# A change to a kernel

A Trainium2 kernel in Tile. Each change is traced through the code before it is run; then its result is given, and at the end why.

## The inputs

From the reference program:

~~~python
D_MODEL = 1024
BATCH = 1
SEQ = 1024
DEPTH = 2
DEC_BATCH = 1
DEC_SEQ = 32
PAST_LEN = 512
CHUNK = 64
Q_BLOCK = 128
N_MIXERS = 2
N_SSD = (DEPTH + 1) // 2
N_SB = DEPTH // 2
SSD_EXPAND = 2
D_INNER = SSD_EXPAND * D_MODEL
SSD_HEADDIM = 64
SSD_HEADS = D_INNER // SSD_HEADDIM
SSD_GROUPS = 8
SSD_HPG = SSD_HEADS // SSD_GROUPS
SSD_STATE = 128
SSD_CONV = 4
CONV_DIM = D_INNER + 2 * SSD_GROUPS * SSD_STATE
D_IN_PROJ = 2 * D_INNER + 2 * SSD_GROUPS * SSD_STATE + SSD_HEADS
SB_HEADS = 16
SB_HEADDIM = D_MODEL // SB_HEADS
SB_SCALE = 1.0 / math.sqrt(SB_HEADDIM)
D_FF = 4 * D_MODEL
EPS = 1e-6
kernel_name = 'hybrid_ssd_stickbreaking_stream_step'
_first_inputs = setup_inputs
_narrow_inputs = setup_inputs
~~~

The reference program's inputs, by name, type and shape:

~~~text
x_prompt: float32 [1, 1024, 1024]
x_sample: float32 [1, 32, 1024]
state_ssm: float32 [1, 1, 32, 64, 128]
state_conv: float32 [1, 1, 3, 4096]
cache_k: float32 [1, 1, 512, 16, 64]
cache_v: float32 [1, 1, 512, 16, 64]
norm_mix: float32 [2, 1024]
norm_mlp: float32 [2, 1024]
ssd_in_w: float32 [1, 1024, 6176]
ssd_conv_w: float32 [1, 4, 4096]
ssd_conv_b: float32 [1, 4096]
ssd_dt_bias: float32 [1, 32]
ssd_a_log: float32 [1, 32]
ssd_d: float32 [1, 32]
ssd_norm_w: float32 [1, 2048]
ssd_out_w: float32 [1, 2048, 1024]
sb_qkv_w: float32 [1, 1024, 3072]
sb_q_gain: float32 [1, 64]
sb_k_gain: float32 [1, 64]
sb_out_w: float32 [1, 1024, 1024]
mlp_up: float32 [2, 1024, 4096]
mlp_down: float32 [2, 4096, 1024]
~~~

## The kernel

This version passes the check below. Parts that the changes do not touch are left out, as marked.

~~~python
from contextlib import ExitStack
import concourse.bass as bass
import concourse.tile as tile
from concourse import mybir
from concourse._compat import with_exitstack
F32 = mybir.dt.float32
F32R = mybir.dt.float32r
BF16 = mybir.dt.bfloat16
AF = mybir.ActivationFunctionType
ALU = mybir.AluOpType
PSUM = bass.MemoryType.PSUM
D = 1024
SEQ = 1024
DEC = 32
T = SEQ + DEC
KD = D // 128
NG = 3
GW = T // NG
GRP = [slice(g * GW, (g + 1) * GW) for g in range(NG)]
EPS = 1e-6
PAST = 512
C_ONES = 0
C_BLK = 128
C_ID = 256
C_MASK = 384
C_NMIX = 512
C_NMLP = C_NMIX + 16
C_CW = C_NMLP + 16
C_CB = C_CW + 128
C_SC = C_CB + 32
C_DTB = C_SC + 96
C_AL = C_DTB + 1
C_DS = C_AL + 1
C_NW = C_DS + 16
C_QG = C_NW + 16
# ... lines 36 to 47 stand in the diff
    while j < m:
        side[j]()
        j += 1
def late(make, n):
    box = []
    def go(i):
        if i == 0:
            box.extend(make())
            assert len(box) == n, len(box)
        box[i]()
    return [lambda i=i: go(i) for i in range(n)]
@with_exitstack
def hybrid_step(ctx: ExitStack, tc: tile.TileContext, xt, cst, cbf, w_in, w_out, w_up0, w_dn0, w_qkv, w_o,
                w_up1, w_dn1, ssm0, ck, cv, y_o, pssm_o, sssm_o, conv_o, pk_o, v_o):
    nc = tc.nc
    ve, sc, gp, te = nc.vector, nc.scalar, nc.gpsimd, nc.tensor
    dma = nc.sync.dma_start
    cp = ctx.enter_context(tc.tile_pool(name="cp", bufs=1))
    ap = ctx.enter_context(tc.tile_pool(name="ap", bufs=1))
    wp = ctx.enter_context(tc.tile_pool(name="wp", bufs=2))
    hx = ctx.enter_context(tc.tile_pool(name="hx", bufs=1))
    dp = ctx.enter_context(tc.tile_pool(name="dp", bufs=1, space=bass.MemoryType.DRAM))
    cs = cp.tile([128, NC_COLS], F32, name="cs", tag="cs")
    cb16 = cp.tile([128, 320], BF16, name="cb16", tag="cb16")
    ident = cs[:, C_ID:C_ID + 128]
    ones = cs[:, C_ONES:C_ONES + 128]
    blk = cs[:, C_BLK:C_BLK + 128]
    def col(c, n=1):
        return cs[:, c:c + n]
    rstd = ap.tile([128, T], F32, name="rstd", tag="rstd")
    xg = {}
    def load_w(src, name, split=True):
        if isinstance(src, bass.AP):
            st = wp.tile([128, 1024], F32, name=f"ws_{name}", tag="ws", bufs=2)
            dma(st, src)
            if not split:
                return st
        else:
            st = src
        hi = wp.tile([128, 1024], F32R, name=f"wh_{name}", tag="wh", bufs=3)
        lo = wp.tile([128, 1024], F32R, name=f"wl_{name}", tag="wl", bufs=3)
# ... lines 89 to 95 stand in the diff
            box["w"] = w() if callable(w) else load_w(src, name)
            box["ps"] = [pp.tile([128, 512], F32, name=f"ps_{name}_{g}", tag=tag) for g in range(NG)]
        def kstep(k):
            if k == 0:
                start()
            wh, wl = box["w"]
            xh, xl = xs[k]
            c = k * (1024 // nk) + f0
            for i, (a, b) in enumerate(((wh, xh), (wh, xl), (wl, xh))):
                for g in range(NG):
                    te.matmul(box["ps"][g][:, :GW], a[:, c:c + 128], b[:, GRP[g]],
                              start=(k == 0 and i == 0), stop=(k == nk - 1 and i == 2))
            if k == nk - 1:
                if mid:
                    mid()
                for g in range(NG):
                    evac(g, box["ps"][g][:, :GW])
        def gstep(g, k0):
            if k0 == 0:
                if g == 0:
# ... lines 116 to 131 stand in the diff
            f()
    def xsplit(d, x, gain, name):
        h = ap.tile([128, T], F32R, name=f"xh_{name}", tag=f"xh{d}")
        l = ap.tile([128, T], F32R, name=f"xl_{name}", tag=f"xl{d}")
        if gain is None:
            sc.activation(h, x, AF.Copy)
            ve.tensor_tensor(l, x, h.bitcast(F32), op=ALU.subtract)
        else:
            sc.activation(h, x, AF.Copy, scale=gain)
            ve.scalar_tensor_tensor(l, x, gain, h.bitcast(F32), op0=ALU.mult, op1=ALU.subtract)
        xg[d] = (h, l)
# ... lines 143 to 148 stand in the diff
        ve.scalar_tensor_tensor(q, m, -0.5, q, op0=ALU.mult, op1=ALU.mult)
        ve.scalar_tensor_tensor(out, q, 1.5, out, op0=ALU.add, op1=ALU.mult)
    def colsum(pp, tag, lhs, x, name):
        out = []
        for g in range(NG):
            ps = pp.tile([128, 512], F32, name=f"ss_{name}{g}", tag=tag)
            te.matmul(ps[:, :GW], lhs, x[:, GRP[g]], start=True, stop=True)
            out.append(ps)
        return out
    class Norm:
        def __init__(self, gain_col, tp, name, tag="sq", bufs=2):
            self.tp, self.name, self.gain, self.tag, self.bufs = tp, name, gain_col, tag, bufs
            self.n = 0
        def scratch(self, name):
            return self.tp.tile([128, T], F32, name=f"{name}_{self.name}", tag=self.tag, bufs=self.bufs)
        def add(self, d, x, sq=None, add=None):
            xsplit(d, x, col(self.gain + d), f"{self.name}{d}")
            s = self.scratch(f"sq{d}") if self.n else rstd
            if sq is gp:
                gp.tensor_tensor(s, x, x, op=ALU.mult)
            else:
                sc.activation(s, x, AF.Square)
            if self.n:
                (add or (ve if self.n == KD - 1 else gp)).tensor_tensor(rstd, rstd, s, op=ALU.add)
            self.n += 1
        def finish(self, pp, tag="g"):
            newton(colsum(pp, tag, ones, rstd, self.name), D, rstd, self.scratch("m"), self.scratch("q"))
    def ssd_layer():
# ... lines 177 to 179 left out
        st = ExitStack()
        with st:
            sp = st.enter_context(tc.tile_pool(name="sp", bufs=1))
            qp = st.enter_context(tc.tile_pool(name="qp", bufs=2))
            first = ExitStack()
            pg = first.enter_context(tc.tile_pool(name="p0", bufs=8, space=PSUM))
# ... lines 186 to 190 left out
            nm = Norm(C_NMIX, qp, "n0", tag="cv")
            for d in range(KD):
                x = hx.tile([128, T], F32, name=f"x0_{d}", tag=f"h{d}")
                dma(x, xt[d])
                if d == 0:
                    dma(cs, cst)
                nm.add(d, x, gp if d % 2 else sc, ve)
            dma(cb16, cbf)
# ... lines 199 to 205 left out
            v, dt, u, s, s2, q, acs, rs = (P32(n) for n in ("dtv", "dt", "dtu", "dts", "dts2", "dtq", "acs", "rs"))
            ve.memset(v[:, 256:SW], 0.0)
            def dt_evac(g, ps):
                t0, t1 = g * GW, (g + 1) * GW
                for sg in range(5):
                    lo, hi = max(256 * sg, t0), min(256 * sg + 256, t1, T)
                    if lo < hi:
                        p0, c0 = (32 * sg, lo - 256 * sg) if sg < 4 else (0, lo - 768)
                        ve.tensor_tensor(v[p0:p0 + 32, c0:c0 + hi - lo], ps[96:128, lo - t0:hi - t0],
                                         rstd[96:128, lo:hi], op=ALU.mult)
            def dt_chain():
                na = qp.tile([128, 1], F32, name="na", tag="na", bufs=1)
                sc.activation(na, col(C_AL), AF.Exp)
                sc.activation(v, v, AF.Identity, bias=col(C_DTB))
                sc.activation(u, v, AF.Abs)
                sc.activation(u, u, AF.Exp, scale=-1.0)
# ... lines 222 to 266 left out
            def conv_tile(g, kind):
# ... lines 268 to 272 left out
                def evac(gi, ps):
# ... lines 274 to 286 left out
                    a = qp.tile([128, T + 6], F32, name=f"cv_{g}{kind}", tag="cv", bufs=2)
# ... lines 288 to 298 left out
            def z_tile(g, j):
                fi = 6 * g + 4 + j
                box = {}
                def slot():
                    if g == 7:
                        return hx.tile([128, T], F32, name=f"z_{g}{j}", tag=f"h{j}")
                    return qp.tile([128, T], F32, name=f"z_{g}{j}", tag=f"z{j}", bufs=1)
                def evac(gi, ps):
# ... lines 307 to 311 left out
                        t = qp.tile([128, T + 6], F32, name=f"zt_{g}{j}", tag="cv", bufs=2)
# ... lines 313 to 316 left out
            def scan_thunks(g):
                out = []
                box = {}
                def stage_a(c):
                    w = 128 if c < 8 else 32
                    tk = slice(128 * c, 128 * c + w)
                    B, C, x0, x1 = (slots[g, k] for k in ("B", "C", "x0", "x1"))
                    ab = qp.tile([128, 4, 128], F32, name=f"ab_{g}_{c}", tag="ab", bufs=3)
                    dma(ab[:, :, :w], acs_d[4 * g:4 * g + 4, tk].partition_broadcast(128))
                    A = pa.tile([128, 512], F32, name=f"pa_{g}_{c}", tag="pa", bufs=2)
                    te.matmul(A[0:w, 0:w], B[:, tk], C[:, tk], start=True, stop=True)
                    te.transpose(A[0:w, 128:256], x0[:, tk], ident)
                    te.transpose(A[0:w, 256:384], x1[:, tk], ident)
                    te.transpose(A[0:w, 384:512], B[:, tk], ident)
                    cbm = qp.tile([128, 128], F32, name=f"cbm_{g}_{c}", tag="cbm")
                    ve.tensor_tensor(cbm[0:w, :w], A[0:w, 0:w], cs[0:w, C_MASK:C_MASK + w], op=ALU.mult)
                    L = qp.tile([128, 4, 128], F32, name=f"L_{g}_{c}", tag="L")
                    for h in range(4):
                        ve.tensor_scalar(L[0:w, h, :w], ab[0:w, h, :w], naT[0:w, c, 4 * g + h:4 * g + h + 1], 0.0,
                                         op0=ALU.add, op1=ALU.min)
                    sc.activation(L[0:w, :, :w], L[0:w, :, :w], AF.Exp)
                    ve.tensor_tensor(L[0:w, :, :w], L[0:w, :, :w], cbm[0:w, None, :w].to_broadcast([w, 4, w]), op=ALU.mult)
                    xd = qp.tile([128, 2, 256], F32, name=f"xd_{g}_{c}", tag="xd")
                    xv = A[0:w, 128:384].rearrange("p (h d) -> p h d", d=64)
                    for i, src in enumerate((dtT, ddT)):
                        ve.tensor_tensor(xd[0:w, i, :].rearrange("p (h d) -> p h d", d=64), xv,
                                         src[0:w, c, 4 * g:4 * g + 4, None].to_broadcast([w, 4, 64]), op=ALU.mult)
                    bt = qp.tile([128, 128], F32, name=f"bt_{g}_{c}", tag="bt")
                    sc.activation(bt[0:w, :], A[0:w, 384:512], AF.Copy)
                    if c > 0:
                        sc.activation(ab[:, :, :w], ab[:, :, :w], AF.Exp)
                        gp.tensor_tensor(ab[:, :, :w], ab[:, :, :w],
                                         C[:, None, tk].to_broadcast([128, 4, w]), op=ALU.mult)
                    box[c] = (L, xd, bt, ab)
                def stage_b(c):
                    w = 128 if c < 8 else 32
                    tk = slice(128 * c, 128 * c + w)
                    L, xd, bt, ce = box.pop(c)
                    if c == 8:
                        h = qp.tile([128, 256], F32, name=f"h0_{g}", tag="hst", bufs=3)
                        dma(h, ssm0[g])
                    elif c == 0:
                        h = None
                    else:
                        h = box["h"]
                    Bp = pa.tile([128, 512], F32, name=f"pb_{g}_{c}", tag="pb", bufs=2)
                    te.matmul(Bp[:, 256:512], bt[0:w, :], xd[0:w, 1, :], start=True, stop=True)
                    for hd in range(4):
                        o = Bp[64 * (hd % 2):64 * (hd % 2) + 64, 128 * (hd // 2):128 * (hd // 2) + w]
                        te.matmul(o, xd[0:w, 0, 64 * hd:64 * hd + 64], L[0:w, hd, :w], start=True, stop=(h is None))
                        if h is not None:
                            te.matmul(o, h[:, 64 * hd:64 * hd + 64], ce[:, hd, :w], start=False, stop=True)
                    hn = qp.tile([128, 256], F32, name=f"h_{g}_{c}", tag="hst", bufs=3)
                    if h is None:
                        ve.tensor_copy(hn, Bp[:, 256:512])
                    else:
                        ht = qp.tile([128, 256], F32, name=f"ht_{g}_{c}", tag="ht", bufs=1)
                        gp.tensor_tensor(ht.rearrange("p (h d) -> p h d", d=64), h.rearrange("p (h d) -> p h d", d=64),
                                         een[:, 4 * g:4 * g + 4, c, None].to_broadcast([128, 4, 64]), op=ALU.mult)
                        ve.tensor_tensor(hn, ht, Bp[:, 256:512], op=ALU.add)
                    for j in range(2):
                        x = slots[g, f"x{j}"]
                        ve.scalar_tensor_tensor(x[:, tk], x[:, tk], col(C_DS + 2 * g + j), Bp[:, 128 * j:128 * j + w],
                                                op0=ALU.mult, op1=ALU.add)
                    box["h"] = hn
                    if c == 7:
                        dma(pssm_o[g], hn)
                    if c == 8:
                        dma(sssm_o[g], hn)
                for c in range(9):
                    out.append(lambda c=c: stage_a(c))
                    if c > 0:
                        out.append(lambda c=c: stage_b(c - 1))
                out.append(lambda: stage_b(8))
                return out
            def gate(g):
                ys = [slots[g, f"x{j}"] for j in range(2)]
                box = {}
                def scratch(n):
                    return qp.tile([128, T + 6], F32, name=f"{n}_{g}", tag="cv", bufs=2)[:, :T]
                def a():
                    box["s"] = [scratch(f"gs{j}") for j in range(2)]
                    for j in range(2):
                        gp.tensor_tensor(ys[j], ys[j], slots[g, f"z{j}"], op=ALU.mult)
                        sc.activation(box["s"][j], ys[j], AF.Square)
                    gp.tensor_tensor(box["s"][0], box["s"][0], box["s"][1], op=ALU.add)
                def b():
                    m = qp.tile([128, T], F32, name=f"gm_{g}", tag="gm", bufs=1)
                    newton(colsum(pa, "pb", ones, box["s"][0], f"g{g}"), 256, box["s"][1], m, box["s"][0])
                def c():
                    for j in range(2):
                        ve.scalar_tensor_tensor(ys[j], ys[j], col(C_NW + 2 * g + j), box["s"][1],
                                                op0=ALU.mult, op1=ALU.mult)
                        dma(yn_d[2 * g + j], ys[j])
                return [a, b, c]
            run(gemm(None, [xg[k] for k in range(KD)], pg, dt_evac, "dt", w=lambda: w48, mid=lambda: nm.finish(pg)))
            run(conv_tile(0, "B"))
            run(conv_tile(0, "C"))
            dt_chain()
            run(conv_tile(0, "x0"))
            run(conv_tile(0, "x1"))
            dt_tokens()
            first.close()
            pg = st.enter_context(tc.tile_pool(name="pg", bufs=4, space=PSUM, reuse_waits="tile"))
            pa = st.enter_context(tc.tile_pool(name="pa", bufs=2, space=PSUM, reuse_waits="tile"))
            for g in range(8):
                main, side = [], scan_thunks(g)
                gt = gate(g - 1) if g > 0 else []
                if g > 0:
                    main += z_tile(g - 1, 0) + z_tile(g - 1, 1)
                if g < 7:
                    for k in ("B", "C", "x0", "x1"):
                        main += gt[0:1] + conv_tile(g + 1, k)
# ... lines 430 to 436 stand in the diff
            X = load_x(xt, (2, 3, 4, 5, 0, 1, 6, 7))
            main = []
            for b in range(2):
                main += late(lambda b=b: down_block(w_out[b], load_o(yn_d, b, sp, lambda i: f"pre{i % 2}", 1), X, pg,
# ... lines 441 to 455 stand in the diff
            if j == 0:
                box["w"] = load_w(src[dpair], f"{name}_{dpair}")
            return box["w"]
        for dpair in range(4):
# ... lines 460 to 466 stand in the diff
    def mlp(X, w_up, w_dn, mp, pp, name, done):
        mids = {}
        def up(f):
            def evac(g, ps):
                if g == 0:
                    mids[f] = (mp.tile([128, T], F32R, name=f"mh_{name}{f}", tag="mh", bufs=6),
                               mp.tile([128, T], F32R, name=f"ml_{name}{f}", tag="ml", bufs=6))
                h, l = mids[f]
                v = mp.tile([128, GW], F32, name=f"v_{name}{f}{g}", tag="v", bufs=3)
                ve.scalar_tensor_tensor(v, ps, 0.0, rstd[:, GRP[g]], op0=ALU.max, op1=ALU.mult)
                sc.activation(h[:, GRP[g]], v, AF.Square)
                gp.tensor_tensor(v, v, v, op=ALU.mult)
                ve.tensor_tensor(l[:, GRP[g]], v, h[:, GRP[g]].bitcast(F32), op=ALU.subtract)
            run(gemm(w_up[f], [xg[k] for k in range(KD)], pp, evac, f"u{name}{f}"))
        for f in range(6):
            up(f)
        for b in range(8):
            run(down_block(w_dn[b], [mids[4 * b + i] for i in range(4)], X, pp, f"d{name}{b}",
# ... lines 485 to 559 stand in the diff
                r = slice(64 * h, 64 * h + 64)
# ... lines 561 to 567 stand in the diff
                        te.matmul(z[:, :nn], a[r, qb], b[r, kc], start=(t == 0), stop=(t == 2 and pc < nz - 1))
# ... lines 569 to 645 stand in the diff
        for d in range(KD):
            dma(X[d], src[d])
        return X
    def load_o(src, b, tp, tag, bufs=2, mids=False):
        xs = []
        for i in range(4):
            y = tp.tile([128, T], F32, name=f"yl_{tp.name}{b}{i}", tag=tag(i) if callable(tag) else tag, bufs=bufs)
            dma(y, src[4 * b + i])
            if mids:
                xs.append((tp.tile([128, T], F32R, name=f"yh_{tp.name}{b}{i}", tag="mh", bufs=6),
                           tp.tile([128, T], F32R, name=f"yo_{tp.name}{b}{i}", tag="ml", bufs=6)))
                sc.activation(xs[i][0], y, AF.Copy)
                ve.tensor_tensor(xs[i][1], y, xs[i][0].bitcast(F32), op=ALU.subtract)
            else:
                xsplit(4 * (b % 2) + i, y, None, f"y{b}{i}")
                xs.append(xg[4 * (b % 2) + i])
        return xs
# ... lines 663 to 670 stand in the diff
            run(down_block(w_out[b], load_o(yn_d, b, mp, "sq", mids=b == 3), X, pp, f"o{b}",
                           (lambda d: nm.add(d, X[d])) if b == 3 else None))
        nm.finish(pp)
        def done(d):
            dma(x_d[d], X[d])
            nm2.add(d, X[d])
# ... lines 677 to 685 stand in the diff
        mlp(X, w_up1, w_dn1, mp, pp, "b", lambda d: dma(y_o[d], X[d]))
def _layout(i):
    import ml_dtypes
    import numpy as np
    def tiles(w, kt, fw):
        k, f = w.shape
        a = w.reshape(k // (128 * kt), kt, 128, f // fw, fw).transpose(0, 3, 2, 1, 4)
        return np.ascontiguousarray(a.reshape(k // (128 * kt), f // fw, 128, kt * fw))
    def cols(v):
        return v.reshape(-1, 128).T
    a = {}
    x = np.concatenate([i["x_prompt"][0], i["x_sample"][0]], axis=0)
    a["xt"] = np.ascontiguousarray(x.T).reshape(KD, 128, T)
# ... lines 699 to 706 left out
    c[:, C_CW:C_CW + 128] = i["ssd_conv_w"][0].reshape(4, 32, 128).transpose(2, 1, 0).reshape(128, 128)
    c[:, C_CB:C_CB + 32] = cols(i["ssd_conv_b"])
    c[:, C_SC:C_SC + 96] = i["state_conv"][0, 0].reshape(3, 32, 128).transpose(2, 1, 0).reshape(128, 96)
# ... lines 710 to 713 left out
    c[:, C_QG] = np.tile(i["sb_q_gain"][0], 2)
    c[:, C_KG] = np.tile(i["sb_k_gain"][0], 2)
    a["cst"] = c
    b = np.zeros((128, 320), np.float32)
    b[:, 0:128] = np.eye(128)
    b[:, 128:256] = np.where(r[None] >= r[:, None], -1e30, 0.0)
    b[:64, 256:288] = np.where(r[None, :32] >= r[:64, None] % 32, -1e30, 0.0)
    a["cbf"] = b.astype(ml_dtypes.bfloat16)
    w = i["ssd_in_w"][0]
    f = []
    for g in range(8):
        for s in (4096 + 128 * g, 5120 + 128 * g, 2048 + 256 * g, 2176 + 256 * g, 256 * g, 256 * g + 128):
            f.append(w[:, s:s + 128])
# ... lines 727 to 733 stand in the diff
        a[f"w_up{l}"] = tiles(i["mlp_up"][l], 8, 128)[0]
        a[f"w_dn{l}"] = tiles(i["mlp_down"][l], 4, 256)
    a["ssm0"] = np.ascontiguousarray(i["state_ssm"][0, 0].reshape(8, 256, 128).transpose(0, 2, 1))
    a["ck"] = np.ascontiguousarray(i["cache_k"][0, 0].reshape(PAST, D).T).reshape(8, 128, PAST)
    a["cv"] = np.ascontiguousarray(i["cache_v"][0, 0].reshape(4, 128, 8, 128).transpose(2, 1, 0, 3))
    return a
_INS = ["xt", "cst", "cbf", "w_in", "w_out", "w_up0", "w_dn0", "w_qkv", "w_o", "w_up1", "w_dn1", "ssm0", "ck", "cv"]
_OUTS = {"y": (KD, 128, T), "pssm": (8, 128, 256), "sssm": (8, 128, 256), "conv": (128, 32, 6),
         "pk": (8, 128, T), "v": (8, 128, T)}
def kernel(**inputs):
# ... lines 744 to 749 left out
    for n in _INS:
        arrays[f"in_{n}"] = lay[n]
        args.append(nc.dram_tensor(f"in_{n}", lay[n].shape, mybir.dt.from_np(lay[n].dtype), kind="ExternalInput").ap())
    for n, s in _OUTS.items():
        args.append(nc.dram_tensor(f"out_{n}", s, F32, kind="ExternalOutput").ap())
# ... lines 755 to 758 left out
def _unlay(o):
    import numpy as np
    c = np.ascontiguousarray
    def tokens(a):
        return a.reshape(D, T).T
    y, k, v = tokens(o["y"]), tokens(o["pk"]), tokens(o["v"])
    conv = o["conv"].transpose(2, 1, 0).reshape(6, 4096)
    ps, ss = (c(o[n].transpose(0, 2, 1)).reshape(1, 1, 32, 64, 128) for n in ("pssm", "sssm"))
    heads = (1, 1, -1, 16, 64)
    return (c(y[None, :SEQ]), c(y[None, SEQ:]), ps, c(conv[None, None, 0:3]),
            c(k[:SEQ]).reshape(heads), c(v[:SEQ]).reshape(heads), ss, c(conv[None, None, 3:6]),
            c(k[SEQ:]).reshape(heads), c(v[SEQ:]).reshape(heads))
~~~

## The check

Each version is built for the chip and then run in the instruction-level simulator with its race detector on. The run must end, and the outputs must be finite and agree with the reference within bounds. A version can fail by a data race, a semaphore race, a deadlock, NaN or inf, wrong values, a read of memory that it has not written, or a refusal by the build. The simulator fills memory that was never written with NaN and refuses most reads of bytes that still belong to an earlier tile. Tile gives a tile its slot at its first write; tiles of one tag take their slots in the order in which the code first writes them, while other ready work may be reordered; a deadlock over slots is found when the kernel is built. The race detector takes semaphore waits and drains, with what follows from them, as order. Queue order serves between TensorE's matmuls and transposes, except in the row-tile case below; on another engine it does not order a compute instruction's write after an earlier compute instruction's read, whatever the distance. It also counts as data races, when nothing orders them, two engines on one PSUM bank and 32-partition quadrant, reads included; two matmuls from different row tiles of one tiling mode into one bank and quadrant; and two Pool instructions in which different Q7 cores both read or both write the same 16 partitions, the cores being counted from each operand's start partition. A wait on an engine's compute instruction covers its earlier compute instructions. Most reads of SBUF or PSUM bytes last written under another tensor's name are refused, padding included.

## Change 1, to the kernel above

~~~diff
--- before.py
+++ after.py
@@ -36,12 +36,12 @@
 C_KG = C_QG + 1
 C_HALF = C_KG + 1
 NC_COLS = C_HALF + 4
-def weave(main, side):
+def weave(main, side, lead=0):
     n, m = len(main), len(side)
     j = 0
     for i, f in enumerate(main):
         f()
-        want = (i + 1) * m // n
+        want = max(i + 1 - lead, 0) * m // (n - lead)
         while j < want:
             side[j]()
             j += 1
@@ -89,7 +89,7 @@
         sc.activation(hi, st, AF.Copy)
         ve.tensor_tensor(lo, st, hi.bitcast(F32), op=ALU.subtract)
         return hi, lo
-    def gemm(src, xs, pp, evac, name, f0=0, w=None, tag="g", gmajor=False, mid=None):
+    def gemm(src, xs, pp, evac, name, f0=0, w=None, tag="g", gmajor=False, mid=None, step=4):
         box = {}
         nk = len(xs)
         def start():
@@ -116,16 +116,16 @@
                     box["w"] = w() if callable(w) else load_w(src, name)
                 box["ps"] = pp.tile([128, 512], F32, name=f"ps_{name}_{g}", tag=tag)
             wh, wl = box["w"]
-            for k in range(k0, min(k0 + 4, nk)):
+            for k in range(k0, min(k0 + step, nk)):
                 xh, xl = xs[k]
                 c = k * (1024 // nk) + f0
                 for i, (a, b) in enumerate(((wh, xh), (wh, xl), (wl, xh))):
                     te.matmul(box["ps"][:, :GW], a[:, c:c + 128], b[:, GRP[g]],
                               start=(k == 0 and i == 0), stop=(k == nk - 1 and i == 2))
-            if k0 + 4 >= nk:
+            if k0 + step >= nk:
                 evac(g, box["ps"][:, :GW])
         if gmajor:
-            return [lambda g=g, k=k: gstep(g, k) for g in range(NG) for k in range(0, nk, 4)]
+            return [lambda g=g, k=k: gstep(g, k) for g in range(NG) for k in range(0, nk, step)]
         return [lambda k=k: kstep(k) for k in range(nk)]
     def run(thunks):
         for f in thunks:
@@ -143,6 +143,8 @@
     def newton(pss, n, out, m, q):
         for g, ps in enumerate(pss):
             ve.tensor_scalar(m[:, GRP[g]], ps[:, :GW], 1.0 / n, EPS, op0=ALU.mult, op1=ALU.add)
+        rsqrt(m, out, q)
+    def rsqrt(m, out, q):
         sc.activation(out, m, AF.Ln)
         sc.activation(out, out, AF.Exp, scale=-0.5)
         sc.activation(q, out, AF.Square)
@@ -430,7 +432,7 @@
                         gt = gt[1:]
                 else:
                     main += gt[0:1] + z_tile(7, 0) + gt[1:2] + z_tile(7, 1) + gt[2:3]
-                weave(main, side)
+                weave(main, side, 4)
             dma(conv_o, cvo)
             gt = gate(7)
             gt[0]()
@@ -441,15 +443,15 @@
                                                     f"o{b}", gmajor=True), 24)
             run(main[:5] + gt[1:2] + main[5:10] + gt[2:] + main[10:])
         return yn_d, X
-    def mlp_pools(st, name):
+    def mlp_pools(st, stp, name):
         mp = st.enter_context(tc.tile_pool(name=f"mp{name}", bufs=2, reuse_waits="tile"))
-        pp = st.enter_context(tc.tile_pool(name=f"pp{name}", bufs=8, space=PSUM, reuse_waits="tile"))
+        pp = stp.enter_context(tc.tile_pool(name=f"pp{name}", bufs=8, space=PSUM, reuse_waits="tile"))
         return mp, pp
     def accum(X, d):
         def f(g, ps):
             ve.tensor_tensor(X[d][:, GRP[g]], X[d][:, GRP[g]], ps, op=ALU.add)
         return f
-    def down_block(src, xs, X, pp, name, done=None, gmajor=False):
+    def down_block(src, xs, X, pp, name, done=None, gmajor=False, step=4):
         out = []
         box = {}
         def weights(dpair, j):
@@ -460,7 +462,7 @@
             for j in range(2):
                 d = 2 * dpair + j
                 out += gemm(None, xs, pp, accum(X, d), f"{name}_{d}", f0=128 * j,
-                            w=lambda dpair=dpair, j=j: weights(dpair, j), gmajor=gmajor)
+                            w=lambda dpair=dpair, j=j: weights(dpair, j), gmajor=gmajor, step=step)
                 if done:
                     out.append(lambda d=d: done(d))
         return out
@@ -485,75 +487,94 @@
                            done if b == 7 else None))
             for f in range(4 * b + 6, min(4 * b + 10, 32)):
                 up(f)
-    def attention(o_d, x_d, aa):
+    def attention(o_d, x_d, aa, pp, close_pp):
         at = aa.enter_context(tc.tile_pool(name="at", bufs=2, reuse_waits="tile"))
-        pg = aa.enter_context(tc.tile_pool(name="atg", bufs=2, space=PSUM, reuse_waits="tile"))
-        pz = aa.enter_context(tc.tile_pool(name="atz", bufs=3, space=PSUM, reuse_waits="tile"))
-        pw = aa.enter_context(tc.tile_pool(name="atw", bufs=2, space=PSUM, reuse_waits="tile"))
-        po = aa.enter_context(tc.tile_pool(name="ato", bufs=1, space=PSUM, reuse_waits="tile"))
+        pools = {}
         xs = [xg[k] for k in range(KD)]
         data = {}
-        def project(hp, j):
+        extras = []
+        done = [0]
+        def project(hp, j, first=False):
             box = {}
-            nm = f"{'qkv'[j]}{hp}"
+            nm = f"{'kqv'[j]}{hp}"
+            pt, tag = (pp, "g") if first else (pools["w"], "w")
             def evac(g, ps):
                 if g == 0:
                     box["r"] = at.tile([128, T], F32, name=f"raw_{nm}", tag="raw", bufs=3)
                 ve.tensor_tensor(box["r"][:, GRP[g]], ps, rstd[:, GRP[g]], op=ALU.mult)
                 if g == NG - 1:
-                    (finish_v if j == 2 else finish_qk)()
-            def finish_v():
+                    parts = vparts() if j == 2 else qkparts()
+                    if first:
+                        run(parts)
+                    else:
+                        parts[0]()
+                        extras.extend((done[0] + (3 if j == 2 else 6), f) for f in parts[1:])
+            def vparts():
                 r = box["r"]
-                dma(v_o[hp], r)
                 V = at.tile([128, 9, 128], F32, name=f"V_{hp}", tag="V", bufs=2)
-                for c0, n in ((0, 4), (4, 4), (8, 1)):
-                    ps = pw.tile([128, 4, 128], F32, name=f"vt_{hp}{c0}", tag="w")
+                data[hp, "V"] = V
+                def tr(c0, n):
+                    ps = pt.tile([128, 4, 128], F32, name=f"vt_{hp}{c0}", tag=tag)
                     w = 32 if c0 == 8 else 128
                     for c in range(c0, c0 + n):
                         te.transpose(ps[0:w, c - c0, :], r[:, 128 * c:128 * c + w], ident)
                     sc.activation(V[0:w, c0:c0 + n, :], ps[0:w, :n, :], AF.Copy)
-                data[hp, "V"] = V
-            def finish_qk():
+                    if c0 == 8:
+                        data[hp, "ready"] = True
+                return [lambda: dma(v_o[hp], r), lambda: tr(0, 4), lambda: tr(4, 4), lambda: tr(8, 1)]
+            def qkparts():
                 r = box["r"]
-                sq = at.tile([128, T], F32, name=f"sq_{nm}", tag="p", bufs=2)
+                sq = at.tile([128, T], F32, name=f"sq_{nm}", tag="sq", bufs=1)
                 m = at.tile([128, T], F32, name=f"hm_{nm}", tag="hm", bufs=1)
                 rs = at.tile([128, T], F32, name=f"rs_{nm}", tag="rs", bufs=1)
-                sc.activation(sq, r, AF.Square)
-                newton(colsum(pw, "w", blk, sq, nm), 64, rs, m, sq)
-                ve.scalar_tensor_tensor(r, r, col(C_QG if j == 0 else C_KG), rs, op0=ALU.mult, op1=ALU.mult)
-                h = hx.tile([128, SEQ], F32R, name=f"h_{nm}", tag=f"h{4 * (hp % 2) + 2 * j}")
-                l = hx.tile([128, SEQ], F32R, name=f"l_{nm}", tag=f"h{4 * (hp % 2) + 2 * j + 1}")
-                sc.activation(h, r[:, :SEQ], AF.Copy)
-                ve.tensor_tensor(l, r[:, :SEQ], h.bitcast(F32), op=ALU.subtract)
-                data[hp, j] = (h, l)
-                if j == 1:
-                    dma(pk_o[hp], r)
-                    ks = at.tile([128, DEC], F32, name=f"ks_{hp}", tag="ks", bufs=2)
-                    ve.tensor_copy(ks, r[:, SEQ:])
-                    data[hp, "ks"] = ks
-                else:
-                    qs = at.tile([128, 2 * DEC], F32, name=f"qs_{hp}", tag="qs", bufs=2)
-                    gp.memset(qs, 0.0)
-                    ve.tensor_copy(qs[0:64, 0:DEC], r[0:64, SEQ:])
-                    ve.tensor_copy(qs[64:128, DEC:], r[64:128, SEQ:])
-                    data[hp, "qs"] = qs
-            return gemm(w_qkv[3 * hp + j], xs, pg, evac, nm, gmajor=True)
-        def attend(hp):
-            box = {}
-            def stick(z, W, np_, nm):
-                p = at.tile([128, T], F32, name=f"p_{nm}", tag="p", bufs=2)
-                b = at.tile([128, T], F32, name=f"b_{nm}", tag="b", bufs=2)
-                c = 0
-                for ps, w in z:
-                    sc.activation(p[0:np_, c:c + w], ps[0:np_, :w], AF.Sigmoid, scale=-0.125)
-                    sc.activation(b[0:np_, c:c + w], ps[0:np_, :w], AF.Sigmoid, scale=0.125)
-                    c += w
-                ve.tensor_tensor_scan(p[0:np_, 1:W][:, ::-1], p[0:np_, 1:W][:, ::-1], p[0:np_, 1:W][:, ::-1], 1.0,
-                                      op0=ALU.mult, op1=ALU.bypass)
-                gp.tensor_tensor(b[0:np_, 0:W - 1], b[0:np_, 0:W - 1], p[0:np_, 1:W], op=ALU.mult)
-                return b
-            def stage_a(i, h):
-                (qh, ql), (kh, kl) = data[hp, 0], data[hp, 1]
+                def stat(g):
+                    ps = pt.tile([128, 512], F32, name=f"ss_{nm}{g}", tag=tag)
+                    te.matmul(ps[:, :GW], blk, sq[:, GRP[g]], start=True, stop=True)
+                    ve.tensor_scalar(m[:, GRP[g]], ps[:, :GW], 1.0 / 64, EPS, op0=ALU.mult, op1=ALU.add)
+                    if g == NG - 1:
+                        rest()
+                def rest():
+                    rsqrt(m, rs, sq)
+                    ve.scalar_tensor_tensor(r, r, col(C_KG if j == 0 else C_QG), rs, op0=ALU.mult, op1=ALU.mult)
+                    h = hx.tile([128, SEQ], F32R, name=f"h_{nm}", tag=f"h{4 * (hp % 2) + 2 * j}")
+                    l = hx.tile([128, SEQ], F32R, name=f"l_{nm}", tag=f"h{4 * (hp % 2) + 2 * j + 1}")
+                    sc.activation(h, r[:, :SEQ], AF.Copy)
+                    ve.tensor_tensor(l, r[:, :SEQ], h.bitcast(F32), op=ALU.subtract)
+                    data[hp, j] = (h, l)
+                    if j == 0:
+                        dma(pk_o[hp], r)
+                        ks = at.tile([128, DEC], F32, name=f"ks_{hp}", tag="ks", bufs=2)
+                        ve.tensor_copy(ks, r[:, SEQ:])
+                        data[hp, "ks"] = ks
+                    else:
+                        qs = at.tile([128, 2 * DEC], F32, name=f"qs_{hp}", tag="qs", bufs=2)
+                        gp.memset(qs, 0.0)
+                        ve.tensor_copy(qs[0:64, 0:DEC], r[0:64, SEQ:])
+                        ve.tensor_copy(qs[64:128, DEC:], r[64:128, SEQ:])
+                        data[hp, "qs"] = qs
+                return [lambda: sc.activation(sq, r, AF.Square)] + [lambda g=g: stat(g) for g in range(NG)]
+            return gemm(w_qkv[3 * hp + j], xs, pp if first else pools["g"], evac, nm, gmajor=not first, step=1)
+        def stick(z, W, np_, nm):
+            p = at.tile([128, SEQ], F32, name=f"p_{nm}", tag="p", bufs=2)
+            b = at.tile([128, SEQ], F32, name=f"b_{nm}", tag="b", bufs=3)
+            c = 0
+            for ps, w in z:
+                sc.activation(p[0:np_, c:c + w], ps[0:np_, :w], AF.Sigmoid, scale=-0.125)
+                sc.activation(b[0:np_, c:c + w], ps[0:np_, :w], AF.Sigmoid, scale=0.125)
+                c += w
+            ve.tensor_tensor_scan(p[0:np_, 1:W][:, ::-1], p[0:np_, 1:W][:, ::-1], p[0:np_, 1:W][:, ::-1], 1.0,
+                                  op0=ALU.mult, op1=ALU.bypass)
+            gp.tensor_tensor(b[0:np_, 0:W - 1], b[0:np_, 0:W - 1], p[0:np_, 1:W], op=ALU.mult)
+            return b
+        class Unit:
+            def __init__(self, hp, i, h):
+                self.hp, self.i, self.h = hp, i, h
+                self.cost = 0.375 * (i + 1) + 0.1
+                self.pieces = [(c0, min(4, i + 1 - c0)) for c0 in range(0, i + 1, 4)]
+                self.ps, self.wt = {}, {}
+            def scores(self):
+                hp, i, h = self.hp, self.i, self.h
+                (kh, kl), (qh, ql) = data[hp, 0], data[hp, 1]
                 W = 128 * (i + 1)
                 nz = 1 if W <= 512 else 2
                 n = W // nz
@@ -561,7 +582,7 @@
                 qb = slice(128 * i, 128 * i + 128)
                 zs = []
                 for pc in range(nz):
-                    z = pz.tile([128, 512], F32, name=f"z_{hp}{i}{h}{pc}", tag="z")
+                    z = pools["z"].tile([128, 512], F32, name=f"z_{hp}{i}{h}{pc}", tag="z")
                     nn = max(n, 256)
                     kc = slice(pc * n, pc * n + nn)
                     for t, (a, b) in enumerate(((qh, kh), (qh, kl), (ql, kh))):
@@ -569,77 +590,122 @@
                     if pc == nz - 1:
                         te.matmul(z[:, n - 128:n], cb16[:, 0:128], cb16[:, 128:256], start=False, stop=True)
                     zs.append((z, n))
-                box[i, h] = stick(zs, W, 128, f"{hp}{i}{h}")
-            def stage_b(i, h):
-                b = box.pop((i, h))
+                self.b = stick(zs, W, 128, f"{hp}{i}{h}")
+            def transposes(self, c0, n):
+                nm = f"{self.hp}{self.i}{self.h}{c0}"
+                ps = pools["w"].tile([128, 4, 128], F32, name=f"wt_{nm}", tag="w")
+                for c in range(n):
+                    te.transpose(ps[:, c, :], self.b[:, 128 * (c0 + c):128 * (c0 + c) + 128], ident)
+                wt = at.tile([128, 4, 128], F32, name=f"wts_{nm}", tag="wt", bufs=3)
+                if c0 == 0:
+                    sc.activation(wt[:, :n, :], ps[:, :n, :], AF.Copy)
+                else:
+                    ve.tensor_copy(wt[:, :n, :], ps[:, :n, :])
+                self.wt[c0] = wt
+            def products(self, c0, n):
+                hp, i, h = self.hp, self.i, self.h
                 V = data[hp, "V"]
-                if h == 0:
-                    box["o"] = po.tile([128, 512], F32, name=f"o_{hp}{i}", tag="o")
-                o = box["o"]
-                for c0 in range(0, i + 1, 4):
-                    n = min(4, i + 1 - c0)
-                    ps = pw.tile([128, 4, 128], F32, name=f"wt_{hp}{i}{h}{c0}", tag="w")
-                    for c in range(n):
-                        te.transpose(ps[:, c, :], b[:, 128 * (c0 + c):128 * (c0 + c) + 128], ident)
-                    wt = at.tile([128, 4, 128], F32, name=f"wts_{hp}{i}{h}{c0}", tag="wt", bufs=3)
-                    if c0 == 0:
-                        sc.activation(wt[:, :n, :], ps[:, :n, :], AF.Copy)
-                    else:
-                        ve.tensor_copy(wt[:, :n, :], ps[:, :n, :])
-                    for c in range(n):
-                        te.matmul(o[64 * h:64 * h + 64, :128], V[:, c0 + c, 64 * h:64 * h + 64], wt[:, c, :],
-                                  start=(c0 + c == 0), stop=(c0 + c == i))
-                if h == 1:
-                    sc.activation(data[hp, "O"][:, 128 * i:128 * i + 128], o[:, :128], AF.Copy)
-            def sample_a():
+                if h == 0 and c0 == 0:
+                    data[hp, "o"] = pools["o"].tile([128, 512], F32, name=f"o_{hp}{i}", tag="o")
+                o = data[hp, "o"]
+                for c in range(n):
+                    te.matmul(o[64 * h:64 * h + 64, :128], V[:, c0 + c, 64 * h:64 * h + 64], self.wt[c0][:, c, :],
+                              start=(c0 + c == 0), stop=(c0 + c == i))
+                if h == 1 and c0 + n == i + 1:
+                    O = data[hp, "O"]
+                    sc.activation(O[:, 128 * i:128 * i + 128], o[:, :128], AF.Copy)
+                    if i == 7:
+                        dma(o_d[hp], O)
+        class Sample:
+            cost = 4.0
+            pieces = [(0, 5)]
+            def __init__(self, hp):
+                self.hp = hp
+            def scores(self):
+                hp = self.hp
                 data[hp, "O"] = at.tile([128, T], F32, name=f"O_{hp}", tag="O", bufs=1)
                 k = at.tile([128, PAST], F32, name=f"ck_{hp}", tag="ck", bufs=1)
                 dma(k, ck[hp])
-                c = at.tile([128, 4, 128], F32, name=f"cv_{hp}", tag="cvs", bufs=1)
-                dma(c, cv[hp])
-                box["cv"] = c
-                z0 = pz.tile([128, 512], F32, name=f"zs_{hp}", tag="z")
-                z1 = pz.tile([128, 512], F32, name=f"zt_{hp}", tag="z")
+                self.cv = at.tile([128, 4, 128], F32, name=f"cv_{hp}", tag="cvs", bufs=1)
+                dma(self.cv, cv[hp])
+                z0 = pools["z"].tile([128, 512], F32, name=f"zs_{hp}", tag="z")
+                z1 = pools["z"].tile([128, 512], F32, name=f"zt_{hp}", tag="z")
                 qs = data[hp, "qs"]
                 te.matmul(z0[0:64, :PAST], qs, k, start=True, stop=True)
                 te.matmul(z1[0:64, :DEC], qs, data[hp, "ks"], start=True, stop=False)
                 te.matmul(z1[0:64, :DEC], cb16[:, 0:64], cb16[:, 256:288], start=False, stop=True)
-                box["s"] = stick([(z0, PAST), (z1, DEC)], PAST + DEC, 64, f"s{hp}")
-            def sample_b():
-                b = box.pop("s")
-                ps = pw.tile([128, 8, 64], F32, name=f"wt_s{hp}", tag="w")
+                self.b = stick([(z0, PAST), (z1, DEC)], PAST + DEC, 64, f"s{hp}")
+            def transposes(self, c0, n):
+                hp = self.hp
+                ps = pools["w"].tile([128, 8, 64], F32, name=f"wt_s{hp}", tag="w")
                 for c in range(5):
                     w = 128 if c < 4 else DEC
-                    te.transpose(ps[0:w, c, :], b[0:64, 128 * c:128 * c + w], ident[0:64, 0:64])
-                wt = at.tile([128, 5, 64], F32, name=f"wts_s{hp}", tag="wt", bufs=3)
-                sc.activation(wt[:, 0:4, :], ps[:, 0:4, :], AF.Copy)
-                sc.activation(wt[0:DEC, 4, :], ps[0:DEC, 4, :], AF.Copy)
-                o = po.tile([128, 512], F32, name=f"o_s{hp}", tag="o")
+                    te.transpose(ps[0:w, c, :], self.b[0:64, 128 * c:128 * c + w], ident[0:64, 0:64])
+                self.wt = at.tile([128, 5, 64], F32, name=f"wts_s{hp}", tag="wt", bufs=3)
+                sc.activation(self.wt[:, 0:4, :], ps[:, 0:4, :], AF.Copy)
+                sc.activation(self.wt[0:DEC, 4, :], ps[0:DEC, 4, :], AF.Copy)
+            def products(self, c0, n):
+                hp, wt = self.hp, self.wt
+                o = pools["o"].tile([128, 512], F32, name=f"o_s{hp}", tag="o")
                 for c in range(4):
-                    te.matmul(o[:, :64], box["cv"][:, c, :], wt[:, c, :], start=(c == 0), stop=False)
+                    te.matmul(o[:, :64], self.cv[:, c, :], wt[:, c, :], start=(c == 0), stop=False)
                 te.matmul(o[:, :64], data[hp, "V"][0:DEC, 8, :], wt[0:DEC, 4, :], start=False, stop=True)
                 O = data[hp, "O"]
                 for h in range(2):
                     r = slice(64 * h, 64 * h + 64)
                     sc.activation(O[r, SEQ:], o[r, DEC * h:DEC * h + DEC], AF.Copy)
-            units = [(sample_a, sample_b)]
-            for i in range(8):
-                for h in range(2):
-                    units.append((lambda i=i, h=h: stage_a(i, h), lambda i=i, h=h: stage_b(i, h)))
-            out = []
-            for n, (a, _) in enumerate(units):
-                out.append(a)
-                if n:
-                    out.append(units[n - 1][1])
-            out.append(units[-1][1])
-            out.append(lambda: dma(o_d[hp], data[hp, "O"]))
-            return out
         for j in range(3):
-            run(project(0, j))
-        for hp in range(7):
-            weave(project(hp + 1, 0) + project(hp + 1, 1) + project(hp + 1, 2), attend(hp))
-        X = load_x(x_d, range(8))
-        weave(down_block(w_o[0], load_o(o_d, 0, at, "raw", 3), X, pg, "p0", gmajor=True), attend(7))
+            run(project(0, j, True))
+        close_pp()
+        for n, b in (("g", 2), ("z", 3), ("w", 2), ("o", 1)):
+            pools[n] = aa.enter_context(tc.tile_pool(name=f"at{n}", bufs=b, space=PSUM, reuse_waits="tile"))
+        units = []
+        for hp in range(8):
+            units += [Sample(hp)] + [Unit(hp, i, h) for i in range(8) for h in range(2)]
+        per = len(units) // 8
+        STEP = 0.447
+        X = []
+        def fill(steps, n):
+            for _ in range(min(n, len(steps))):
+                while extras and extras[0][0] <= done[0]:
+                    extras.pop(0)[1]()
+                    if steps:
+                        steps.pop(0)()
+                        done[0] += 1
+                if steps:
+                    steps.pop(0)()
+                    done[0] += 1
+        with tc.manual_schedule(engines={mybir.EngineType.PE}):
+            units[0].scores()
+            units[1].scores()
+            for hp in range(8):
+                mine = units[per * hp:per * hp + per]
+                if hp < 7:
+                    steps = project(hp + 1, 0) + project(hp + 1, 1) + project(hp + 1, 2)
+                else:
+                    X += load_x(x_d, range(8))
+                    steps = down_block(w_o[0], load_o(o_d, 0, at, "raw", 3), X, pools["g"], "p0", gmajor=True, step=1)
+                total = sum(u.cost for u in mine) + STEP * len(steps)
+                all_steps, given, spent = len(steps), 0, 0.0
+                for n, u in enumerate(mine):
+                    if per * hp + n + 2 < len(units):
+                        units[per * hp + n + 2].scores()
+                    spent += u.cost
+                    want = round((total * (n + 1) / per - spent) / STEP)
+                    k = max(0, min(want, all_steps) - given)
+                    given += k
+                    tail = min(k, 2 * len(u.pieces))
+                    fill(steps, k - tail)
+                    for pc in u.pieces:
+                        u.transposes(*pc)
+                    for pc in u.pieces:
+                        fill(steps, 2 if tail else 0)
+                        while (u.hp, "ready") not in data:
+                            extras.pop(0)[1]()
+                        u.products(*pc)
+                fill(steps, len(steps))
+            for _, f in extras:
+                f()
         return X
     def load_x(src, order):
         X = [hx.tile([128, T], F32, name=f"X_{src.tensor.name}{d}", tag=f"h{order[d]}") for d in range(KD)]
@@ -663,8 +729,9 @@
     yn_d, X = ssd_layer()
     x_d = dp.tile([KD, 128, T], F32, name="x_d", tag="x_d")
     o_d = dp.tile([KD, 128, T], F32, name="o_d", tag="o_d")
+    stp = ExitStack()
     with ExitStack() as st:
-        mp, pp = mlp_pools(st, "a")
+        mp, pp = mlp_pools(st, stp, "a")
         nm = Norm(C_NMLP, mp, "n1")
         nm2 = Norm(C_NMIX + 8, mp, "n2")
         for b in range(2, 4):
@@ -677,9 +744,9 @@
         mlp(X, w_up0, w_dn0, mp, pp, "a", done)
         nm2.finish(pp)
     with ExitStack() as st:
-        X = attention(o_d, x_d, st)
+        X = attention(o_d, x_d, st, pp, stp.close)
     with ExitStack() as st:
-        mp, pp = mlp_pools(st, "b")
+        mp, pp = mlp_pools(st, st, "b")
         nm = Norm(C_NMLP + 8, mp, "n3")
         run(down_block(w_o[1], load_o(o_d, 1, mp, "sq", mids=True), X, pp, "p1", lambda d: nm.add(d, X[d])))
         nm.finish(pp)
@@ -727,7 +794,7 @@
     f.append(w[:, 6048:6176])
     a["w_in"] = tiles(np.concatenate(f, axis=1), 8, 128)[0]
     a["w_out"] = tiles(i["ssd_out_w"][0], 4, 256)
-    qkv = i["sb_qkv_w"][0].reshape(D, 3, 8, 128).transpose(0, 2, 1, 3).reshape(D, 3 * D)
+    qkv = i["sb_qkv_w"][0].reshape(D, 3, 8, 128)[:, [1, 0, 2]].transpose(0, 2, 1, 3).reshape(D, 3 * D)
     a["w_qkv"] = tiles(qkv, 8, 128)[0]
     a["w_o"] = tiles(i["sb_out_w"][0], 4, 256)
     for l in range(2):
~~~

### Trace

1. The hunks, in order.
- `weave` gains `lead`; the thunk index of the side work shifts.
- `gemm` gains `step`; `gstep` covers `step` values of k, and the thunk list uses the same stride.
- `newton` is split, its tail becoming `rsqrt(m, out, q)`.
- The scan loop calls `weave(main, side, 4)`.
- `mlp_pools` takes a second stack `stp` for PSUM pool `pp`; `down_block` passes `step`.
- `attention`: projections run in k, q, v order, with deferred `extras`; scores run two units ahead; tag `sq` (1 buffer) is new, `b` goes to 3 buffers, and `p`/`b` are `[128, SEQ]`; PSUM pools g 2, z 3, w 2, o 1 open after `close_pp()`; PE is under `tc.manual_schedule`; for pair 7 `load_x`, `load_o` and `down_block` are interleaved.
- The driver holds `pp` in `stp`; `_layout` permutes the qkv columns by `[1, 0, 2]`.

2. `weave`. At the last thunk `want = (n - 4) * m // (n - 4) = m`, so all side thunks run. For g=0, main is four conv tiles, more than 4 thunks if each has the usual eight k-steps. Side work only moves later within its own weave, and all of it still ends there. The bodies of the conv buffers are left out; no failure is visible in the printed lines.

3. `step=1`. `gstep(g, k0)` runs k0 only; start is at k=0,i=0, stop at k=nk-1,i=2, and evac runs when `k0 + 1 >= nk`. Projections give 3·8 = 24 thunks, the down block 3·4 = 12 per d. With step 4 the old grouping is kept. Closed by `range(0, nk, step)`.

4. Column order. The host places k, q, v at `3*hp + 0, 1, 2`. `rest` uses `C_KG` for j=0, writes `pk_o` and `ks` there, and `qs` for j=1. `scores` unpacks `(kh, kl), (qh, ql) = data[hp, 0], data[hp, 1]`. Values agree.

5. PSUM space. `pp` has 8 banks and is closed by `close_pp()` before 2+3+2+1 = 8 banks are opened. The first projections use `pp` with tag g. The bank count fits. The SBUF total cannot be formed, because pool `at` grows but the other tiles are partly left out.

6. Is `data[hp+1, ...]` present when scores run ahead? Sample(hp+1).scores is called at n=15, Unit(hp+1,0,0).scores at n=16. Cost sum is 4 + 28.6 = 32.6, steps 72·0.447 = 32.184, per unit 3.811. Wanted steps: n=0: 0, n=1: 7, n=8: 49, n=10: 57, n=16: 72. The q projection ends with step 48, and its extras fall due six steps after it. They run by about n=10, and over-filling only makes this earlier. `qs`, `ks` and both h/l pairs exist by n=15.

7. Slots in pairs 0 to 6. At iteration n, b tiles of n, n+1 and n+2 live: three buffers. The slot for n+3 is freed by `transposes` of n, earlier in PE order. Unit pieces take at most 2 `wt` of 3. O is first written in `Sample.products`, after the previous pair's DMA in code. V has 2 buffers, and V(hp+2) needs the slot of V(hp), whose products are over. h/l use h0–h3 for even pairs and h4–h7 for odd, so pair hp+1 writes the set freed by hp-1. No cycle here.

8. Pair 7, `load_o(o_d, 0, at, "raw", 3)`: four `yl` tiles after raw_k7, raw_q7, raw_v7. yl0 and yl1 take freed slots; yl2 needs raw_v7's, still read by the pending `tr` extras, or the one that yl0 or yl1 frees after its split. Does PE need yl2 before those transposes? total = 32.6 + 96·0.447 = 75.512, per unit 4.442; n=0 wants round(0.442/0.447) = 1, so tail = 1 and `fill(steps, 2)` runs before the `ready` loop. The extras are due at D+3 while `done` is D+1, so the two steps are k=0 and k=1 of d=0, using xs[0] and xs[1] only. Then `while (u.hp, "ready") not in data` issues the three `tr`. yl2 is freed before step k=2. This one closes.

9. Pair 7, `X += load_x(x_d, range(8))`. `load_x` makes X[d] with `tag=f"h{order[d]}"`, so X[4] takes tag h4, in pool `hx` with `bufs=1`. Who holds h4? Pair 7 has `h` of k at `f"h{4 * (hp % 2) + 2 * j}"` = h4, its l at h5, and q at h6, h7. They are read by every `scores` of pair 7. The last of these, Unit(7,7,1), is unit 16 of the pair, issued at n=14 as `units[per * hp + n + 2]`. The DMA into X[4] therefore needs the PE matmuls of that call to finish.

10. Where do the steps of d=4 fall in PE order? Twelve thunks per d put d=4 at steps 48 to 59. Before the scores of n=14 the fills through n=13 have run: spent is 23.675, 14·4.442 = 62.19, (62.19 - 23.675)/0.447 = 86. At least 86 steps therefore precede the last scores in code order, more with the extra fills.

11. Can these steps run without X[4]? `accum` is `ve.tensor_tensor(X[d][:, GRP[g]], X[d][:, GRP[g]], ps, ...)`, reading X[4] and the PSUM tile. Pool g has 2 banks. Step 48 (d=4, g=0) takes one bank and step 52 (g=1) the other. Step 56 (g=2, k=0) writes a third tile and needs the bank of g=0, which is released by the accum that waits for X[4].

12. The cycle: the PE matmul at step 56 waits for the accum of (d=4, g=0); that waits for the DMA to X[4]; that waits for release of `h` of k7 in h4; that waits for the PE matmuls of Unit(7,7,1).scores; those come after step 86 in PE order. The former code had the same `range(8)` tags and 2 banks, but without the manual schedule ready scores could be taken ahead of the blocked down-projection. Now `with tc.manual_schedule(engines={mybir.EngineType.PE})` covers both, and as its name and use say, PE follows the written order. The Trainium skill's "PSUM" page says matmuls start and complete in program order, so the chip's queue offers no way round either.

13. Remaining places. `Sample.products` and the unit products share one o bank in order, each evacuated by ScalarE before reuse. In the woven projections `stat` takes one w bank per g and reads it at once. The final `for _, f in extras` adds nothing after V7 is ready. `rstd` is only read in attention. No race is seen.

14. Ranking. The yl2 order of step 8 closes. The wait on X[4] does not: it follows from fixed counts, 2 banks and one h4 slot, on every order that keeps PE as written. It should be met as a slot deadlock when the kernel is built, before any value is computed. The remaining doubt is whether the manual schedule binds PE strictly.

Verdict before the run: it deadlocks (chance of passing: 8 in 100).

### Result

The version deadlocked.

~~~text
DeadlockException: Deadlock detected!
Tile X_x_d_86424_21663 (needed by I-21671, InstDMACopy from kernel.py::713) is waiting for a slot of tag 'h4' of pool 'hx' (bufs=1); all of that tag's slots are held by h_k7_21100.
Tile X_x_d_86425_21664 (needed by I-21672, InstDMACopy from kernel.py::713) is waiting for a slot of tag 'h5' of pool 'hx' (bufs=1); all of that tag's slots are held by l_k7_21101.
Tile X_x_d_86426_21665 (needed by I-21673, InstDMACopy from kernel.py::713) is waiting for a slot of tag 'h6' of pool 'hx' (bufs=1); all of that tag's slots are held by h_q7_21328.
Tile X_x_d_86427_21666 (needed by I-21674, InstDMACopy from kernel.py::713) is waiting for a slot of tag 'h7' of pool 'hx' (bufs=1); all of that tag's slots are held by l_q7_21329.
Tile wh_p1_1_22677 (needed by I-22679, InstActivation from kernel.py::89) is waiting for a slot of tag 'wh' of pool 'wp' (bufs=3); all of that tag's slots are held by wh_p0_2_22034, wh_p0_3_22252, wh_p1_0_22575.
Tile ws_p1_3_22883 (needed by I-22884, InstDMACopy from kernel.py::82) is waiting for a slot of tag 'ws' of pool 'wp' (bufs=2); all of that tag's slots are held by ws_p1_1_22675, ws_p1_2_22779.
Tile ps_p0_4_2_22094 (needed by I-22095, InstMatmult from kernel.py::123) is waiting for a slot of tag 'g' of pool 'atg' (bufs=2); all of that tag's slots are held by ps_p0_4_0_22038, ps_p0_4_1_22073.
If the tiles on a line above must be live at the same time, raise bufs= for their tag or give some of them another tag.
  line 822, in kernel: with tile.TileContext(nc) as tc:
~~~

## Trying a fix

Steps 9 to 12 found it: X_x_d_86424_21663 waits for h4, held by h_k7_21100, and ps_p0_4_2_22094 is step 56, short of a bank in atg (bufs=2). The repair must place the down-projection steps of d=4 to 7 after pair 7's last scores.

~~~diff
--- before.py
+++ after.py
@@ -686,4 +686,6 @@
                     X += load_x(x_d, range(8))
                     steps = down_block(w_o[0], load_o(o_d, 0, at, "raw", 3), X, pools["g"], "p0", gmajor=True, step=1)
+                cut = len(steps) // 2 if hp == 7 else len(steps)
+                steps, held = steps[:cut], steps[cut:]
                 total = sum(u.cost for u in mine) + STEP * len(steps)
                 all_steps, given, spent = len(steps), 0, 0.0
@@ -704,4 +706,5 @@
                             extras.pop(0)[1]()
                         u.products(*pc)
+                steps += held
                 fill(steps, len(steps))
             for _, f in extras:
~~~

Pair 7 interleaves only the 48 steps of d=0 to 3, whose X tiles take h0 to h3, free since pair 6. The other 48 follow all of pair 7's scores, so h4 to h7 can be released. At n=0 the pacing now wants no step, so the V7 transposes precede every down-projection step. The remaining risk is a race or wrong value that the deadlock hid. Chance of passing: 80 in 100.

The patched version passed the check.

The pass confirms that the reordered steps of pair 7 remove the cycle that the build reported; the version was run in the simulator, not on a chip. The patch cures the fault but gives up half of that pair's interleaving: the 48 held steps follow its last products too, later than its last scores. "The repair must place" is too strong: steps 48 to 55 fill the two banks without waiting for a slot that pair 7's scores hold, and free tags for `X[4]` to `X[7]`, if SBUF has room for them, would also break the cycle.

## Why change 1 failed

The deciding rule, a fixed PE order against slot release, comes from the code and the message: a matmul that waits for a PSUM bank must not stand ahead of the matmuls whose reads release the slot that the bank's evacuation needs. The same tags and two banks stand in the kernel before the change, where no manual schedule fixed PE's order and ready scores could likely pass the blocked down-projection.

On a chip. The build stops while the instructions are being ordered, so no program exists and nothing reaches a chip.

The trace in hindsight. Steps 9 to 12 decided it, and the cause is the one reported; their counts hold when recounted.

Step 3's 24 thunks hold only for the woven projections: the three of pair 0 have `gmajor=not first` false and give eight `kstep` thunks each. Nothing later rests on it.

Step 6 is false in "extras fall due six steps after it": `done[0] + 6` is taken before the increment, so they are due at 53 steps, five after the 48th. The conclusion there stands.

Step 9 is slightly wrong in saying that h4 to h7 are read by every `scores` of pair 7: of the pair's projected tiles `Sample.scores` reads only `qs` and `ks`, while every `Unit.scores` reads all four. The last reader it names is right.

The failing result settles step 14's doubt whether the manual schedule binds PE; step 12's account of the former code rested on a guess about the scheduler. Step 2 rested on left-out conv bodies, step 5 on an SBUF total that could not be formed; the patched version passed with both as they are.

To carry over. When a change fixes PE's order over interleaved work, check for each woven matmul that the slots its evacuation needs, here single-buffer tags still read by later matmuls of that order, can be released without any matmul placed at or after the one that next needs that evacuation's PSUM bank.
